# A change to a kernel

A Trainium2 kernel in raw Bass. Each change is traced through the code before it is run; then its result is given, and at the end why.

## The inputs

From the reference program:

~~~python
D_MODEL = 1024
BATCH = 1
SEQ = 512
DEPTH = 1
HEAD_DIM = 64
N_FOX_HEADS = 8
N_SB_HEADS = 8
FOX_WIDTH = N_FOX_HEADS * HEAD_DIM
SB_WIDTH = N_SB_HEADS * HEAD_DIM
MIX_WIDTH = FOX_WIDTH + SB_WIDTH
IN_COLS = 3 * FOX_WIDTH + 3 * SB_WIDTH + N_FOX_HEADS
Q_BLOCK = 128
N_MEM = 256
N_MEM_HEADS = 4
MEM_HEAD_DIM = D_MODEL // N_MEM_HEADS
D_FF = ((8 * D_MODEL // 3 + 255) // 256) * 256
CONV_WIDTH = 3
EPS = 1e-6
DEPTH_2 = 2
CHUNK = 64
N_A = DEPTH_2 // 2
N_B = DEPTH_2 - N_A
GMLP_BLOCK = 128
GATE_DIM = 2 * D_MODEL
A_GROUPS = 8
A_GROUP_DIM = GATE_DIM // A_GROUPS
B_HEADS = 8
QK_NOPE = 128
QK_ROPE = 64
V_HEAD = 128
Q_LORA = 384
KV_LORA = 256
ROPE_THETA = 10000.0
D_FF_2 = 4 * D_MODEL
_drawn_inputs = setup_inputs
def setup_inputs(seed=0):
    out = dict(first_inputs(seed))
    for name, value in second_inputs(seed + 1).items():
        if name != "x":
            out[name + "_2"] = value
    return out
def setup_inputs(seed=0):
    import zlib
    import numpy as np
    out = dict(_drawn_inputs(seed))
    spreads = {}
    factors = {'fox_out_g': 4.748,
     'sb_out_g': 4.637,
     'xattn_norm_g': 8.0,
     'mem_norm_g': 8.0,
     'ffn_norm_g': 4.35,
     'conv_b': 4.477,
     'a_ln_v_g_2': 4.817,
     'a_ln_v_b_2': 8.0,
     'b_q_norm_g_2': 8.0,
     'kv_src_norm_g_2': 4.44,
     'kv_a_norm_g_2': 3.653}
    for name, (base, spread) in spreads.items():
        noise = np.random.default_rng([zlib.crc32(name.encode()), seed]).standard_normal(out[name].shape)
        drawn = base * np.exp(spread * noise) if base else spread * noise
        out[name] = __import__('jax').numpy.asarray(drawn.astype(out[name].dtype))
    for name, factor in factors.items():
        out[name] = (out[name] * factor).astype(out[name].dtype)
    return out
~~~

## The kernel

This version passes the check below. Parts that the changes do not touch are left out, as marked.

~~~python
from contextlib import ExitStack
import numpy as np
import concourse.bass as bass
from concourse import mybir
F32 = mybir.dt.float32
F32R = mybir.dt.float32r
I32 = mybir.dt.int32
ALU = mybir.AluOpType
ACT = mybir.ActivationFunctionType
AX = mybir.AxisListType
P = 128
S = 512
D = 1024
KT = D // P
TT = S // P
# ... lines 16 to 24 left out
NOPE, ROPE, VH = 128, 64, 128
# ... lines 26 to 33 left out
VECTORS = [
# ... lines 35 to 37 left out
    [("a_ln_v_g_2", 16), ("a_ln_v_b_2", 16), ("b_q_norm_g_2", 3), ("kv_src_norm_g_2", 8),
     ("kv_a_norm_g_2", 2), ("final_norm_g_2", 8)],
# ... lines 40 to 119 left out
def build(nc, w, out):
# ... lines 121 to 123 left out
    with ExitStack() as ctx:
        def sb(name, shape, dt=F32):
            return ctx.enter_context(nc.sbuf_tensor(name, shape, dt))
        def sem(name):
            return ctx.enter_context(nc.semaphore(name))
# ... lines 129 to 138 left out
        ones = sb("ones", [P, P])
# ... lines 140 to 152 left out
        x_stage, mem_stage = at(0, TT, D), at(14336, MT, D)
# ... lines 154 to 156 left out
        x_squares, mem_squares = at(4096, TT, D), at(10240, MT, D)
        sq, sq_normed = at(0, KT, S), at(4096, KT, S)
        fox_q, fox_k, fox_v = at(0, 8, S), at(4096, 8, S), at(8192, TT, S)
        sb_k, mixed = at(4096, 4, S), at(10240, TT, S)
        squared, row_stats = at(19456, S), at(19968, 80)
        mem_k, mem_v, sb_v = at(12288, KT, NMEM), at(6144, MT, D), at(14336, TT, S)
# ... lines 163 to 170 left out
        gm_v, gm_u = at(0, TT, GATE), at(8192, 16, S)
# ... lines 172 to 174 left out
        mla_q, mla_k, mla_v, mla_qr = at(0, 8, S), at(4096, 8, S), at(8192, TT, 1024), at(12288, 8, S)
# ... lines 176 to 178 left out
        y_final, out_stage = at(4096, KT, S), at(8192, TT, D)
        OUT_PIECES = [(half, t) for half in range(2) for t in range(TT)]
# ... lines 181 to 187 left out
        bank = [ctx.enter_context(nc.psum_tensor(f"bank{i}", [P, S], F32)) for i in range(8)]
        tile_bank, s_bank, pt_bank, o_bank = bank[0:4], bank[4:6], bank[6], bank[7]
        col_bank, stat_bank, f_bank = pt_bank, o_bank, s_bank[1]
# ... lines 191 to 204 left out
        consts = sem("consts")
        masks_ready = sem("masks_ready")
        mla_ones = sem("mla_ones")
        mla_masked = sem("mla_masked")
        w_loaded = [sem("w_loaded0"), sem("w_loaded1")]
        w_hi_done = sem("w_hi_done")
        w_split = sem("w_split")
        w_split_pool = sem("w_split_pool")
        tile_full = sem("tile_full")
        tile_taken = sem("tile_taken")
        vec_t = sem("vec_t")
        hi_done = sem("hi_done")
        h_ready = sem("h_ready")
        g_ready = sem("g_ready")
        sq_done = sem("sq_done")
        acc_ready = sem("acc_ready")
        stat_full = sem("stat_full")
        std_done = sem("std_done")
        diag_ready = sem("diag_ready")
        spread_full = sem("spread_full")
        rows_ready = sem("rows_ready")
        own = sem("own")
        act_own = sem("act_own")
        act_out = sem("act_out")
        t_made = sem("t_made")
        s_full = sem("s_full")
        s_max = sem("s_max")
        s_taken = sem("s_taken")
        p_ready = sem("p_ready")
        pt_full = sem("pt_full")
        pt_taken = sem("pt_taken")
        pv_done = sem("pv_done")
        o_taken = sem("o_taken")
        c_ready = sem("c_ready")
        c_loaded = sem("c_loaded")
# ... lines 240 to 245 stand in the diff
        out_scalar = sem("out_scalar")
        stored = sem("stored")
        def cols_view(t, slot):
            return t[:, slot, :].rearrange("p (k n) -> p k n", n=COLS)
        def rows_view(t, slot):
            return t[:, slot, :].rearrange("p (k n) -> p k n", k=2)
        def quarter_view(t, slot):
            return t[:, slot, :].rearrange("p (k n) -> p k n", k=4)
        def gain(name, i=0):
            c = COLUMN[name] + i
            return vec[:, c:c + 1]
        def out_banks(tiles):
            four = [tile_bank[(tiles + q) % 4] for q in range(4)]
            return four + [s_bank[0], s_bank[1], o_bank, four[0]]
        UNITS = [(h, i) for h in range(8) for i in range(TT)]
        BLOCKS = [(h, i) for i in range(TT) for h in range(HEADS)]
        KEYS_AT = [s for s in range(16) for _ in range(2)]
        SB_VALUES_AT = range(16, 32)
        MEM_VALUES_AT = [s for s in range(8) for _ in range(2)] + list(range(8, 24))
        TURN_AT = (4, 8)
        MIX_AT = range(26, 34)
        MEM_UNITS = [(h, i) for h in range(MEM_HEADS) for i in range(TT)]
        FOX_PIECES, SB_PIECES = (5, 6, 9, 10, 13, 14, 18, 20, 27, 28, 33, 34), (1, 2, 5, 6, 10, 12, 18, 20, 27, 29)
        MEM_PIECES, MLA_PIECES = (2, 3, 13, 14, 17, 18), (5, 6, 21, 22, 29, 30)
        GATED_HI = [g_hi[:, 0:4, :], h_hi[:, 0:4, :], h_hi[:, 4:8, :], g_hi[:, 0:4, :]]
        GATED_LO = [g_lo[:, 0:4, :], h_lo[:, 0:4, :], h_lo[:, 4:8, :], g_lo[:, 0:4, :]]
        GROUP = {"fox": HEADS, "sb": HEADS, "mem": 2, "mla": TT}
        def keys(kind, i):
            return NMEM if kind == "mem" else P * (i + 1)
        CHUNKS, ENDS, LOADS = [], [], []
        passed, loads = 0, [0, 0]
        stream, NOT_SHARED = weight_stream(w)
        for item in stream:
            passed += item[1]
            if item[0] != "tiles":
# ... lines 281 to 289 left out
        def split_piece(c, j):
            size, _, _, used = CHUNKS[c]
            at = slice(j * size // PIECES, (j + 1) * size // PIECES)
# ... lines 293 to 298 left out
        def _(sp):
# ... lines 300 to 314 left out
            for k in range(4):
# ... lines 316 to 318 left out
                cut = slice(512 * half, 512 * half + 512)
                sp.dma_start(out.rearrange("(t p) n -> p t n", p=P)[:, t:t + 2, cut], out_stage[:, t:t + 2, cut])\
# ... lines 321 to 323 left out
        def _(pool):
            def in_turn(n, ins):
                ins.then_inc(consts, 1)
# ... lines 327 to 329 left out
            in_turn(2, G.memset(ones[:], 1.0))
# ... lines 331 to 374 left out
        def _(pe):
            chunk, tile, h_n, g_n, stats = Count(), Count(), Count(), Count(), Count()
# ... lines 377 to 381 left out
            def next_bank():
                if tile.n >= 4:
                    pe.wait_ge(tile_taken, tile.n - 3)
                return tile_bank[tile.n % 4]
            def full(last):
                last.then_inc(tile_full, 1)
# ... lines 388 to 398 left out
            def h_tiles(n=KT, first=0, cut=slice(0, S)):
                return [(h_hi[:, first + k, cut], h_lo[:, first + k, cut]) for k in range(n)]
            def mem_tiles(cut=slice(0, NMEM)):
                views = [t[:].rearrange("p a b -> p (a b)").rearrange("p (k n) -> p k n", n=NMEM) for t in (g_hi, g_lo)]
                return [(views[0][:, k, cut], views[1][:, k, cut]) for k in range(KT)]
            def w_tiles(n, cut, view=cols_view):
                slot = chunk.n % 2
                return [(view(w_hi, slot)[:, k, cut], view(w_lo, slot)[:, k, cut]) for k in range(n)]
            def by_feature(tiles=2, moving=None, arrive=None, n_tokens=S, first=0, pair=False):
                wait_chunk()
                for j in range(first, tiles):
                    dst = next_bank()[:, 0:n_tokens]
                    full(split_sum(dst, w_tiles(KT, slice(P * j, P * j + P)), moving or h_tiles(),
# ... lines 412 to 414 left out
            def token_part(first, half, t, ks, arrive=None):
                if t == 0 and ks[0] == 0:
                    wait_chunk()
                if half == 0 and ks[0] == 0:
                    pe.wait_ge(tile_taken, first + t - 3)
                for k in ks:
                    if arrive is not None and t == 0:
                        pe.wait_ge(h_ready, arrive + 4 * half + k + 1)
                    (a_hi, a_lo), = h_tiles(1, 4 * half + k, slice(P * t, P * t + P))
                    b_hi, b_lo = w_tiles(4, slice(0, 512), quarter_view)[k]
                    dst = tile_bank[(first + t) % 4][:]
# ... lines 426 to 430 left out
                if t == TT - 1 and ks[-1] == 3:
                    chunk.n += 1
            def by_token(arrive=None, between=lambda: None, at_part=(0, TT - 1)):
                first = tile.n
                for half in range(2):
                    for t in range(TT):
# ... lines 437 to 439 left out
            def back(granule, tiles=range(KT), in_h=False):
# ... lines 441 to 451 left out
                for n in tiles:
                    dst = next_bank()
                    full(split_sum(dst[:], w_tiles(2, slice(P * n, P * n + P), rows_view), moving))
                if tiles[-1] == KT - 1:
                    chunk.n += 1
            def down():
# ... lines 458 to 460 left out
                for k in range(4):
                    pe.wait_ge(g_ready, g_n.n + k + 1)
                    for n in range(4):
                        if k == 0:
                            pe.wait_ge(tile_taken, first + n - 3)
                        last = split_sum(tile_bank[(first + n) % 4][:], w_tiles(4, slice(P * n, P * n + P), quarter_view),
# ... lines 467 to 472 left out
                for n in range(4):
                    dst = next_bank()
                    full(split_sum(dst[:], w_tiles(4, slice(P * n, P * n + P), quarter_view), moving))
                chunk.n += 1
            def stat(acc, tokens=S, by_col=False, bank=stat_bank):
                pe.wait_ge(acc_ready, stats.n + 1)
                if group.n:
                    pe.wait_ge(o_taken, group.n)
                if stats.n:
                    pe.wait_ge(std_done, stats.n)
                if bank is not None:
                    last = nc.tensor.matmul(bank[:, 0:tokens], ones[:], acc, start=True, stop=True)
                for t in range(tokens // P if by_col else 0):
                    last = nc.tensor.matmul(col_bank[:, t:t + 1], acc[:, P * t:P * t + P], ones[:, 0:1],
                                            start=True, stop=True)
                last.then_inc(stat_full, 1)
                stats.n += 1
            def attention(kind, units, scores, values, n_after=lambda s: None, v_tiles=0, late=lambda s: 0):
# ... lines 491 to 494 left out
                for s in range(n + 3):
                    if s < n:
                        u = first + s
                        if s == 0 or late(s - 1) != late(s):
                            pe.wait_ge(tile_taken, v_end - v_tiles - late(s))
# ... lines 500 to 503 left out
                    if 0 <= s - 3 < n:
# ... lines 505 to 507 left out
                        if s == 3 and v_tiles:
                            pe.wait_ge(tile_taken, v_end)
# ... lines 510 to 529 left out
            def several(ops):
                for j, (dst, a, b, first, last) in enumerate(ops):
                    ins = nc.tensor.matmul(dst, a, b, start=first, stop=last)
                return ins
            def keep_busy(n):
                for _ in range(n):
                    nc.tensor.matmul(tile_bank[3][:, 0:P], ones[:], ones[:], start=True, stop=True)
# ... lines 537 to 544 left out
            def spread(n, dst, src):
                pe.wait_ge(diag_ready, n)
                nc.tensor.matmul(dst, ones[:], src, start=True, stop=True).then_inc(spread_full, 1)
            def turn_x(n):
# ... lines 549 to 554 left out
                for t in range(TT):
# ... lines 556 to 564 left out
            def mem_keys(piece):
# ... lines 566 to 568 left out
                dst = next_bank()[:, 0:NMEM] if quarter == 0 else tile_bank[tile.n % 4][:, 0:NMEM]
                last = split_sum(dst, w_tiles(KT, slice(P * j, P * j + P)), mem_tiles(),
# ... lines 571 to 575 left out
            def mem_values_of(piece):
# ... lines 577 to 579 left out
                b = next_bank() if piece % 8 == 0 else tile_bank[tile.n % 4]
                last = split_sum(b[:, COLS * t:COLS * t + COLS], mem_tiles(slice(P * t, P * t + P)),
                                 w_tiles(KT, slice(0, COLS)), part=range(2 * quarter, 2 * quarter + 2))
# ... lines 583 to 585 left out
            def turn_mixed(n):
                b = next_bank()
                for t in range(TT):
# ... lines 589 to 601 left out
            def first_part(n, k):
# ... lines 603 to 606 left out
                cut = slice(P * n, P * n + P)
                stationary = [tuple(quarter_view(v, q // 4)[:, q % 4, cut] for v in (w_hi, w_lo)) for q in range(KT)]
                return split_sum(tile_bank[n][:], stationary, h_tiles(), part=range(k, k + 1))
# ... lines 610 to 624 left out
            spread(2, col_bank[:, 0:NMEM], diag_mem)
# ... lines 626 to 628 left out
            split_sum(f_bank[:], w_tiles(KT, slice(0, P)), h_tiles()).then_inc(f_full, 1)
# ... lines 630 to 641 left out
            def first_queries(ks):
                if ks[0] == 0:
                    wait_chunk()
                dst = next_bank() if ks[0] == 0 else tile_bank[tile.n % 4]
                last = split_sum(dst[:], w_tiles(KT, slice(0, P)), h_tiles(), part=ks)
# ... lines 647 to 674 left out
            def of_fox(half, piece):
                n, ks = piece // 2, range(2 * (piece % 2), 2 * (piece % 2) + 2)
                if piece == 0:
                    wait_chunk()
                    pe.wait_ge(tile_taken, fox_end)
                dst = next_bank() if piece % 2 == 0 else tile_bank[tile.n % 4]
                last = split_sum(dst[:], w_tiles(4, slice(P * n, P * n + P), quarter_view), h_tiles(4), part=ks)
# ... lines 682 to 696 left out
            for k in range(4):
                pe.wait_ge(tile_taken, sb_end - 3 + k)
                for n in range(4):
                    if k == 0:
                        pe.wait_ge(tile_taken, first + n - 3)
                    last = split_sum(tile_bank[(first + n) % 4][:], w_tiles(4, slice(P * n, P * n + P), quarter_view),
# ... lines 703 to 707 left out
            for n in range(4):
                dst = next_bank()
                full(split_sum(dst[:], w_tiles(4, slice(P * n, P * n + P), quarter_view), moving))
# ... lines 711 to 713 left out
            stat(sq[:, 0, :])
# ... lines 715 to 729 left out
            stat(sq[:, 0, :])
# ... lines 731 to 736 left out
            def two_stats():
                pe.wait_ge(acc_ready, stats.n + 2)
                pe.wait_ge(std_done, stats.n)
                for j, acc in enumerate((sq[:, 0, :], sq_normed[:, 0, :])):
                    for t in range(TT):
                        last = nc.tensor.matmul(col_bank[:, TT * j + t:TT * j + t + 1], acc[:, P * t:P * t + P],
                                                ones[:, 0:1], start=True, stop=True)
                last.then_inc(stat_full, 2)
                stats.n += 2
# ... lines 746 to 759 left out
            for half in range(2):
# ... lines 761 to 763 left out
                full(nc.tensor.matmul(b[:], ones[:], ws_t[:, 4 * half:4 * half + 4, :], start=True, stop=True))
# ... lines 765 to 768 left out
            def spatial(n):
                for c in range(4):
                    b = next_bank()
                    for t in range(TT):
# ... lines 773 to 775 left out
            def out_half(n, half):
                wait_chunk()
                for c in range(4):
                    dst = next_bank()
                    for k in range(4):
                        if half == 0 and c == 0:
                            pe.wait_ge(g_ready, g_n.n + k + 1)
                        last = split_sum(dst[:], w_tiles(4, slice(P * c, P * c + P), quarter_view),
# ... lines 784 to 797 left out
            def mlp():
                by_feature(arrive=h_n.n)
                h_n.n += KT
                stat(sq[:, 0, :])
# ... lines 802 to 810 left out
            stat(sq[:, 0, :])
# ... lines 812 to 814 left out
            stat(lat_sq[:, 0, :])
# ... lines 816 to 824 left out
            for p in range(4):
                wait_chunk()
                slot = chunk.n % 2
                views = [t[:, slot, 0:1152].rearrange("p (k n) -> p k n", n=384) for t in (w_hi, w_lo)]
                for j in (2, 0, 1):
                    dst = next_bank()
                    full(split_sum(dst[:], [(views[0][:, k, P * j:P * j + P], views[1][:, k, P * j:P * j + P])
                                            for k in range(3)], h_tiles(3)))
                chunk.n += 1
                halves_swapped(1 + p)
                if p == 1:
                    stat(lat_sq[:, 3, :], by_col=True, bank=None)
            spread(5, stat_bank[:], diag_kv)
            pe.wait_ge(h_ready, h_n.n + 2)
            h_n.n += 2
            for c in range(2):
                wait_chunk()
                for h in range(4):
                    dst = next_bank()
                    full(split_sum(dst[:], w_tiles(2, slice(256 * h, 256 * h + P), rows_view), h_tiles(2, 3)))
                slot = chunk.n % 2
                vals = [tuple(rows_view(t, slot)[:, k, :].rearrange("p (h n) -> p h n", n=256)[:, :, P:256]
                              for t in (w_hi, w_lo)) for k in range(2)]
                for t in range(TT):
                    dst = next_bank()
                    full(split_sum(dst[:].rearrange("p (h n) -> p h n", n=P),
                                   h_tiles(2, 3, slice(P * t, P * t + P)), vals))
                chunk.n += 1
            def mla_scores(h, i, dst):
                n = P * (i + 1)
                return several([(dst, mla_q[:, h, P * i:P * i + P], mla_k[:, h, 0:n], True, False),
                                (dst, mla_qr[:, h, P * i:P * i + P], rope_k[h % 2][:, 0:n], False, True)])
            def mla_values(h, i, pt):
                return several([(o_bank[:, P * i:P * i + P], mla_v[:, k, P * h:P * h + P],
                                 pt[:, P * k:P * k + P], k == 0, k == i) for k in range(i + 1)])
            attention("mla", UNITS, mla_scores, mla_values,
                      lambda s: back((s - 12) // 8, [(s - 12) % 8]) if s >= 12 else None, v_tiles=4)
# ... lines 862 to 874 stand in the diff
                    last = nc.tensor.transpose(out_banks(tile.n)[q][:, P * n:P * n + P],
                                               y_final[:, 4 * half + n, P * t:P * t + P], ident[:])
                last.then_inc(out_full, 1)
        @block.vector
        def _(dve):
            V = nc.vector
            tile, hi_n, g_n, mine, stats, acts, made = (Count() for _ in range(7))
            sq_n, unit, group = Count(), Count(), Count()
            def keep_order(ins):
                ins.then_inc(own, 1)
                mine.n += 1
            def settle():
                dve.wait_ge(own, mine.n)
            low_n = Count()
            def split_low(pieces=PIECES):
                for _ in range(pieces):
                    if low_n.n < PIECES * len(CHUNKS):
                        c, j = low_n.n // PIECES, low_n.n % PIECES
                        low_n.n += 1
                        if j == 0 or not SHARED[c]:
                            hi, lo, src = split_piece(c, j)
                            dve.wait_ge(w_hi_done, PIECES * c + j + 1)
                            V.tensor_tensor(lo, src, hi.bitcast(F32), ALU.subtract).then_inc(w_split, 1)
            def take(fn):
                dve.wait_ge(tile_full, tile.n + 1)
                b = tile_bank[tile.n % 4]
                fn(b).then_inc(tile_taken, 1)
                tile.n += 1
            def low_half(lo, hi, src, scale, ready):
                dve.wait_ge(hi_done, hi_n.n + 1)
                hi_n.n += 1
                if scale is None:
                    V.tensor_tensor(lo, src, hi.bitcast(F32), ALU.subtract).then_inc(ready, 1)
                else:
                    V.scalar_tensor_tensor(lo, src, scale, hi.bitcast(F32), ALU.mult, ALU.subtract).then_inc(ready, 1)
            def lo_h(n, name):
                g = mix0_gain[:, n:n + 1] if name == "final, mix0" else gain(name, n)
# ... lines 912 to 919 left out
            def sum_squares(s, n_tiles):
# ... lines 921 to 923 left out
                while n > 1:
                    m = n // 2
                    ins = V.tensor_tensor(s[:, 0:m, :], s[:, 0:m, :], s[:, n - m:n, :], ALU.add)
                    n -= m
                    if n > 1:
                        keep_order(ins)
                        settle()
                ins.then_inc(acc_ready, 1)
            def finish_rstd(row, col=None):
                stats.n += 1
                dve.wait_ge(std_done, stats.n)
# ... lines 935 to 938 left out
            def put_on_diagonal(dst, col, n=TT):
# ... lines 940 to 943 left out
            def back_tile(n):
                take(lambda b: V.tensor_tensor(x[:, n, :], b[:], x[:, n, :], ALU.add))
# ... lines 946 to 970 left out
            def attention(kind, units, out_group, between):
                n, per = len(units), GROUP[kind]
                first = unit.n
                for s in range(n + 4):
                    if 0 <= s - 2 < n:
# ... lines 976 to 982 left out
                        elif kind == "sb":
# ... lines 984 to 1027 left out
            for j, (col, dst, n) in enumerate(((rstd_col[:, 0:4], diag_x, TT), (rstd_col[:, 4:6], diag_mem, MT))):
# ... lines 1029 to 1042 left out
            def head_queries(rows, then):
                for n in range(4):
                    def two_heads(b):
                        for j in range(2):
                            r = slice(HD * j, HD * j + HD)
# ... lines 1048 to 1052 left out
            def fox_keys(then):
                for n in range(4):
                    def two_heads(b):
                        for j in range(2):
                            r = slice(HD * j, HD * j + HD)
# ... lines 1058 to 1069 left out
            head_queries(lambda r: slice(0, HD), lambda n: split_low() if n == 1 else None)
# ... lines 1071 to 1074 left out
            V.tensor_scalar(f_z[0:8, :], f_z[0:8, :], b_forget[0:8], None, ALU.add).then_inc(t_made, 1)
            made.n += 1
            m_hi, m_lo = (t[:].rearrange("p a b -> p (a b)").rearrange("p (k n) -> p k n", n=NMEM) for t in (g_hi, g_lo))
            def lows_of_mem(pair):
                for n in (2 * pair, 2 * pair + 1):
                    low_half(m_lo[:, n, :], m_hi[:, n, :], mem_t[:, n, :], gain("mem_norm_g", n), h_ready)
            def beside_keys(n):
# ... lines 1082 to 1087 left out
                if n == 0:
# ... lines 1089 to 1094 left out
                    V.tensor_tensor_scan(f_z[0:8, :], one_col[0:8].to_broadcast([8, S]), f_a[0:8, :], 0.0,
                                         ALU.mult, ALU.add).then_inc(c_ready, 1)
            fox_keys(beside_keys)
            lows_of_mem(3)
            for t in range(TT):
# ... lines 1100 to 1115 left out
            def normed():
# ... lines 1117 to 1120 left out
                for t in range(TT):
                    ins = V.tensor_scalar(mixed[:, t, :], mixed[:, t, :], mix_rs[:, t:t + 1], None, ALU.mult)
                ins.then_inc(t_made, 1)
                made.n += 1
            def take_mixed(hi, lo, name, n):
                dve.wait_ge(hi_done, hi_n.n + 1)
                hi_n.n += 1
                take(lambda b: V.scalar_tensor_tensor(lo[:, n, :], b[:], gain(name, n), hi[:, n, :].bitcast(F32),
                                                      ALU.mult, ALU.subtract))
            def beside_fox(s):
# ... lines 1131 to 1133 left out
                for t in range(TT):
# ... lines 1135 to 1165 left out
            sum_squares(sq, KT)
# ... lines 1167 to 1193 left out
            sum_squares(sq, KT)
# ... lines 1195 to 1201 left out
            def gated(pair):
                def w_col(name, j):
                    return gain(name, 2 * pair + (j % 2) + 22 * (j // 2))
                for j in range(4):
                    acts.n += 1
                    dve.wait_ge(act_out, acts.n)
                    keep_order(V.scalar_tensor_tensor(conv_y[:, j, :], conv_u[:, j, 1:S + 1], w_col("conv_w1", j),
                                                      conv_y[:, j, :], ALU.mult, ALU.add))
                for j in range(4):
                    dve.wait_ge(own, mine.n - 3 + j)
                    V.scalar_tensor_tensor(conv_y[:, j, :], conv_u[:, j, 0:S], w_col("conv_w0", j),
                                           conv_y[:, j, :], ALU.mult, ALU.add).then_inc(t_made, 1)
# ... lines 1214 to 1243 left out
            sum_squares(sq, KT)
# ... lines 1245 to 1247 left out
            keep_order(V.tensor_tensor(both, of_x, col_bank[:, TT:2 * TT], ALU.mult))
# ... lines 1249 to 1256 left out
            def gate_values(n):
                for t in range(TT):
# ... lines 1259 to 1266 left out
            dve.wait_ge(tile_taken, tile.n)
# ... lines 1268 to 1273 left out
            for t in range(TT):
# ... lines 1275 to 1289 left out
            for t in range(TT):
                ins = V.tensor_scalar(gm_v[:, t, :], gm_v[:, t, :], ln_mv[:, t, 0:1], ln_std[:, t:t + 1],
                                      ALU.subtract, ALU.mult)
                if t < TT - 1:
# ... lines 1294 to 1296 left out
            ins.then_inc(gm_ready, 1)
            for n in range(5, 14):
# ... lines 1299 to 1301 left out
                if n < 5 + KT:
                    V.scalar_tensor_tensor(x[:, n - 5, :], x[:, n - 5, :], gain("final_norm_g", n - 5),
                                           rstd[:, 0, :], ALU.mult, ALU.mult)
            def spatial_biases(n):
                for j in range(4):
                    keep_order(V.scalar_tensor_tensor(bias_of[j][:, 0, :], ws_sum[:, 2 * n + j // 2, :],
                                                      gain("a_ln_v_b_2", 4 * n + j), bs_all[:, 2 * n + j // 2, :],
                                                      ALU.mult, ALU.add))
                settle()
            def take_spatial(n):
                lows_done()
                for j in range(4):
                    take(lambda b: V.scalar_tensor_tensor(
                        t_four[:, j, :].rearrange("p (t n) -> p t n", n=P), b[:].rearrange("p (t n) -> p t n", n=P),
                        gain("a_ln_v_g_2", 4 * n + j), bias_of[j].to_broadcast([P, TT, P]), ALU.mult, ALU.add))
            def times_u(n, j):
                dve.wait_ge(tile_taken, spatial_end + j - 3)
# ... lines 1319 to 1362 left out
            def rope_angles(step):
                if step == 0:
                    for j in range(2):
                        rows = slice(64 - 64 * j, 128 - 64 * j)
                        V.memset(rope_k[j][rows, :], MASKED).then_inc(mla_ones, 1)
                        V.memset(rope_k[1 - j][rows, :], 1.0).then_inc(mla_ones, 1)
                if step >= 3:
                    j = step - 3
                    rows = slice(64 - 64 * j, 128 - 64 * j)
# ... lines 1372 to 1383 left out
                elif step == 1:
                    keep_order(V.tensor_scalar(turns, ang, 1.0 / (2 * np.pi), 12582912.0, ALU.mult, ALU.add))
# ... lines 1386 to 1388 left out
                elif step == 2:
                    c1 = 6.28125
                    c2 = 0.0019350051879882812
                    c3 = 2 * np.pi - c1 - c2
                    for c in (c1, c2, c3):
                        keep_order(V.scalar_tensor_tensor(ang, turns, -c, ang, ALU.mult, ALU.add))
                        settle()
                else:
                    y = turned[:, step - 3, :]
                    keep_order(V.tensor_scalar(y, ang, float(np.pi / 2) if step == 3 else phase, None, ALU.add))
                    settle()
                    keep_order(V.tensor_scalar(turns, y, float(np.pi), -2 * np.pi, ALU.is_gt, ALU.mult))
                    settle()
                    keep_order(V.tensor_tensor(y, y, turns, ALU.add))
                    settle()
                    V.tensor_scalar(y, y, 3.1415925, -3.1415925, ALU.min, ALU.max).then_inc(t_made, 1)
                    made.n += 1
            def mlp(following):
                sum_squares(sq, KT)
                split_low()
                finish_rstd(rstd[:, 0, :])
                def up(granule):
                    for j in range(2):
                        take(lambda b: V.scalar_tensor_tensor(r_buf[:, j, :], b[:], 0.0, rstd[:, 0, :],
                                                              ALU.max, ALU.mult))
                    for j in range(2):
                        lo_g(granule, j, t_buf[:, j, :])
                    split_low()
                up(0)
                up(1)
                for n in range(7):
                    down()
                    up(0)
                    if following and n < 5:
                        rope_angles(n)
                    up(1)
# ... lines 1425 to 1440 stand in the diff
            mlp("mix1")
            sum_squares(sq, KT)
            split_low()
            for n in range(4):
                low_half(g_lo[:, n, :], g_hi[:, n, :], x[:, n, :], gain("kv_src_norm_g_2", n), h_ready)
            finish_rstd(rstd[:, 0, :])
            for n in range(3):
                take(scaled(lat_q[:, n, :], rstd[:, 0, :]))
                if n == 1:
                    split_low()
            for n in range(4, KT):
                lo_h(n, "kv_src_norm_g_2")
            split_low()
            for n in range(3):
                low_half(h_lo[:, n, :], h_hi[:, n, :], lat_q[:, n, :], gain("b_q_norm_g_2", n), h_ready)
            sum_squares(lat_sq[:, 0:3, :], 3)
            for n in range(2):
                take(scaled(lat_kv[:, n, :], rstd[:, 0, :]))
            split_low()
            acts.n += 2
            dve.wait_ge(act_out, acts.n)
            def rotated(n, tables, others=lambda: None):
                settle()
                dve.wait_ge(rope_copied, n + 1)
                take(lambda b: V.tensor_tensor(rope_a, b[:], tables[0], ALU.mult))
                others()
                take(lambda b: V.tensor_tensor(rope_b, b[:], tables[1], ALU.mult))
                dve.wait_ge(tile_taken, tile.n)
            scale = (NOPE + ROPE) ** -0.5
            finish_rstd(rstd[:, 1, :])
            for j, table in enumerate((rope_cos, rope_sin)):
                keep_order(V.scalar_tensor_tensor(rope_q[:, j, :], table, scale, rstd[:, 1, :], ALU.mult, ALU.mult))
            rotated(0, (rope_cos, rope_sin))
            keep_order(V.tensor_tensor(rope_a, rope_a, rope_b, ALU.add))
            settle()
            for j in range(2):
                r = slice(ROPE * j, ROPE * j + ROPE)
                keep_order(V.tensor_tensor(rope_k[j][r, :], rope_a[r, :], rstd[r, 0, :], ALU.mult))
            split_low()
            for p in range(4):
                rotated(1 + p, (rope_q[:, 0, :], rope_q[:, 1, :]), lambda: [take(scaled(mla_q[:, 2 * p + j, :], rstd[:, 1, :], scale)) for j in range(2)])
                for j in range(2):
                    r = slice(ROPE * j, ROPE * j + ROPE)
                    keep_order(V.tensor_tensor(mla_qr[r, 2 * p + j, :], rope_a[r, :], rope_b[r, :], ALU.add))
                if p == 0:
                    sum_squares(lat_sq[:, 3:5, :], 2)
                    for n in range(2):
                        low_half(h_lo[:, 3 + n, :], h_hi[:, 3 + n, :], lat_kv[:, n, :], gain("kv_a_norm_g_2", n),
# ... lines 1489 to 1494 left out
            for c in range(2):
                for h in range(4):
                    take(scaled(mla_k[:, 4 * c + h, :], rstd_kv))
                for t in range(TT):
# ... lines 1499 to 1518 left out
            stats.n += 1
            dve.wait_ge(std_done, stats.n)
# ... lines 1521 to 1529 left out
        def _(act):
            A = nc.scalar.activation
            tile, hi_n, made, stats, acts, unit = (Count() for _ in range(6))
# ... lines 1533 to 1541 left out
            def split_high(pieces=PIECES):
                for _ in range(pieces):
                    if high_n.n < PIECES * len(CHUNKS):
# ... lines 1545 to 1548 left out
                        elif j == 0:
                            act.wait_ge(w_loaded[c % 2], LOADS[c])
                            if c >= 2:
                                act.wait_ge(tile_full, ENDS[c - 2])
                        A(hi, src, ACT.Copy).then_inc(w_hi_done, 1)
                        high_n.n += 1
            def beside(steps):
                return lambda s: split_high(1) if s + 1 in steps else None
            def taken(n=1):
                tile.n += n
                act.wait_ge(tile_taken, tile.n)
            def squares(s, n, src):
                A(s[:, n, :], src, ACT.Square).then_inc(sq_done, 1)
            def high_half(dst, src, scale=1.0):
                A(dst, src, ACT.Copy, scale=scale).then_inc(hi_done, 1)
                hi_n.n += 1
            def prep(n, name, s=None):
                if name == "final, mix0":
                    high_half(h_hi[:, n, :], x[:, n, :], mix0_gain[:, n:n + 1])
                elif name:
                    high_half(h_hi[:, n, :], x[:, n, :], gain(name, n))
                squares(sq if s is None else s, n, x[:, n, :])
                if not name:
                    A(y_final[:, n, :], x[:, n, :], ACT.Copy, scale=gain("final_norm_g_2", n)).then_inc(y_ready, 1)
            def root(row, col, row_src, col_src, width):
                stats.n += 1
                act.wait_ge(stat_full, stats.n)
                if row is not None:
                    ins = A(row, row_src, ACT.Sqrt, scale=1.0 / width, bias=eps_t)
                if col is not None:
                    ins = A(col, col_src, ACT.Sqrt, scale=1.0 / width, bias=eps_t)
                ins.then_inc(std_done, 1)
            def back(last=False, name=None):
                if not last:
                    tile.n += KT
                    split_high()
                    return
                for n in range(KT):
                    taken()
                    if n == 6:
                        act.wait_ge(tile_full, tile.n + 1)
                    prep(n, name)
# ... lines 1591 to 1597 stand in the diff
                        tile.n += 1
                    if n == 3:
                        split_high()
                act.wait_ge(tile_full, tile.n)
                then()
                split_high()
            def hi_g(granule, from_t=True):
                for j in range(2):
                    if from_t:
                        made.n += 1
                        act.wait_ge(t_made, made.n)
                    high_half(g_hi[:, 2 * (granule % 2) + j, :], t_buf[:, j, :])
            def attention(kind, units, n_after=lambda s: None, n_group=lambda g: None):
                n, per = len(units), GROUP[kind]
                first = unit.n
                for s in range(n + 4):
                    if 0 <= s - 2 < n:
                        u = first + s - 2
                        h, i = units[s - 2]
                        nk = keys(kind, i)
                        act.wait_ge(pt_full, u + 1)
                        if u >= 2:
                            act.wait_ge(pv_done, u - 1)
                        A(prob_t[:, u % 2, 0:nk], pt_bank[:, 0:nk], ACT.Copy).then_inc(pt_taken, 1)
                    if s < n:
                        u = first + s
                        h, i = units[s]
                        nk = keys(kind, i)
                        if kind == "sb":
                            act.wait_ge(s_full, u + 1)
                        else:
                            act.wait_ge(s_max, u + 1 - (0 if kind == "fox" else len(BLOCKS)))
                        if u >= 2:
                            act.wait_ge(pt_full, u - 1)
                        src, dst = s_bank[u % 2][:, 0:nk], prob[:, u % 2, 0:nk]
                        if kind == "sb":
                            A(dst, src, ACT.Sigmoid)
                            A(keep[:, u % 2, 0:nk], src, ACT.Sigmoid, scale=-1.0).then_inc(s_taken, 1)
                        else:
                            total = row_sums[:, u:u + 1] if kind == "fox" else row_sum[:, u % 2:u % 2 + 1]
                            A(dst, src, ACT.Exp, bias=neg_max[:, u % 2:u % 2 + 1], accum_out=total).then_inc(s_taken, 1)
# ... lines 1639 to 1643 left out
            def take_row(n, row, b):
                act.wait_ge(spread_full, n)
                A(row, b, ACT.Copy).then_inc(rows_ready, 1)
            def token_squares(unused, stage, k, col, done):
                A(unused[:, k, :], stage[:, k, :], ACT.Square, accum_out=rstd_col[:, col + k:col + k + 1]).then_inc(done, 1)
            def token_root(col, done, n):
                act.wait_ge(done, n)
                A(col, col, ACT.Sqrt, scale=1.0 / D, bias=eps_t).then_inc(first_std, 1)
            A(rstd_col[:, 11:12], eps_t, ACT.Copy)
            split_high(1)
            act.wait_ge(own, 1)
            for n in range(KT):
                act.wait_ge(x_copied, n + 1)
                high_half(h_hi[:, n, :], x[:, n, :], gain("attn_norm_g", n))
# ... lines 1658 to 1664 left out
            token_root(rstd_col[:, 0:4], x_squared, TT)
# ... lines 1666 to 1671 left out
            take_row(2, rstd[:, 1, 0:NMEM], col_bank[:, 0:NMEM])
# ... lines 1673 to 1676 left out
            A(f_a[0:8, :], f_z[0:8, :], ACT.Abs).then_inc(act_own, 1)
            act.wait_ge(act_own, 1)
            A(f_a[0:8, :], f_a[0:8, :], ACT.Exp, scale=-1.0).then_inc(act_own, 1)
            act.wait_ge(act_own, 2)
            A(f_a[0:8, :], f_a[0:8, :], ACT.Ln, bias=one_col[0:8]).then_inc(act_out, 1)
            acts.n += 1
            for n in range(4):
# ... lines 1684 to 1686 left out
                for k in (2 * n, 2 * n + 1):
                    taken()
                    high_half(m_hi[:, k, :], mem_t[:, k, :], gain("mem_norm_g", k))
            tile.n += 4
            split_high()
            def squares_of_group(first_group, steps):
                def fn(s):
                    if s >= 11 and (s - 4) % HEADS == HEADS - 1:
                        g = (s - 4) // HEADS
                        act.wait_ge(o_taken, first_group + g + 1)
                        A(squared, mixed[:, g, :], ACT.Square, accum_out=mix_ss[:, g:g + 1]).then_inc(act_own, 1)
# ... lines 1698 to 1700 left out
            def mixed_root(n):
                act.wait_ge(act_own, n)
                A(mix_rs, mix_ss, ACT.Sqrt, scale=1.0 / 512, bias=eps_t).then_inc(act_out, 1)
                acts.n += 1
            def high_of_mixed(hi, name, n):
                act.wait_ge(tile_full, tile.n + 1)
                A(hi[:, n, :], tile_bank[tile.n % 4][:], ACT.Copy, scale=gain(name, n)).then_inc(hi_done, 1)
# ... lines 1708 to 1712 left out
            tile.n += KT + TT
# ... lines 1714 to 1738 left out
            def mem_split(g):
                if g % 2:
                    act.wait_ge(o_taken, start_group + g + 1)
                    if g // 2 >= 2:
                        act.wait_ge(tile_full, start_tile + 8 * (g // 2 - 1))
# ... lines 1744 to 1749 left out
            def up(granule):
                for j in range(4):
                    if j % 2:
                        split_high()
                    taken()
                    c = 2 * granule + (j % 2) + 22 * (j // 2)
                    A(conv_y[:, j, :], conv_u[:, j, 2:], ACT.Identity, scale=gain("conv_w2", c),
                      bias=gain("conv_b", c)).then_inc(act_out, 1)
                    acts.n += 1
                made.n += 4
                for j in range(2):
                    act.wait_ge(t_made, made.n - 3 + j)
                    A(conv_s[:, j, :], conv_y[:, j, :], ACT.Silu).then_inc(act_out, 1)
# ... lines 1763 to 1779 left out
            for n in range(KT):
                A(sq_normed[:, n, :], x[:, n, :], ACT.Square, scale=gain("final_norm_g", n)).then_inc(sq_done, 1)
            root(None, rstd_col[:, 0:4], None, col_bank[:, 0:4], D)
# ... lines 1783 to 1785 left out
            def gelu_values(n):
                for t in range(TT):
                    if t in (0, 3):
                        split_high()
                    taken()
                    v = gm_v[:, t, 512 * n:512 * n + 512]
                    A(v, v, ACT.Gelu).then_inc(act_out, 1)
                    acts.n += 1
            def gelu_u(n):
                A(gm_u[:, n, :], gm_u[:, n, :], ACT.Gelu).then_inc(act_out, 1)
# ... lines 1796 to 1804 left out
            taken(2)
            made.n += 1
            act.wait_ge(t_made, made.n)
            A(ln_std, ln_std, ACT.Sqrt, bias=eps_t).then_inc(act_out, 1)
            acts.n += 1
            split_high()
            for n in range(14):
                if n >= 3 and n % 2:
                    split_high()
                if n >= 2:
                    taken()
# ... lines 1816 to 1823 left out
            for n in (14, 15):
                if n == 15:
                    split_high()
                taken()
# ... lines 1828 to 1835 left out
            def mlp(following):
                root(rstd[:, 0, :], None, stat_bank[:], None, D)
                def up(granule):
                    for j in range(2):
                        taken()
                        A(t_buf[:, j, :], r_buf[:, j, :], ACT.Square)
                        A(g_hi[:, 2 * (granule % 2) + j, :], r_buf[:, j, :], ACT.Square).then_inc(hi_done, 1)
# ... lines 1843 to 1846 left out
                for n in range(7):
# ... lines 1848 to 1850 left out
                    if following and n == 5:
                        for j, table in enumerate((rope_cos, rope_sin)):
                            made.n += 1
                            act.wait_ge(t_made, made.n)
                            A(table, turned[:, j, :], ACT.Sin).then_inc(act_out, 1)
# ... lines 1856 to 1859 left out
            for n in range(4):
                high_half(g_hi[:, n, :], x[:, n, :], gain("kv_src_norm_g_2", n))
            root(rstd[:, 0, :], None, stat_bank[:], None, D)
            split_high()
            taken(3)
            for n in range(4, KT):
                high_half(h_hi[:, n, :], x[:, n, :], gain("kv_src_norm_g_2", n))
            split_high()
            for n in range(3):
                high_half(h_hi[:, n, :], lat_q[:, n, :], gain("b_q_norm_g_2", n))
            for n in range(3):
                squares(lat_sq, n, lat_q[:, n, :])
            for n in range(2):
                taken()
                squares(lat_sq, 3 + n, lat_kv[:, n, :])
            split_high()
            def copy_rope(n):
                act.wait_ge(tile_full, tile.n + 1)
                A(rope_raw[:, n % 2, :], tile_bank[tile.n % 4][:], ACT.Copy).then_inc(rope_copied, 1)
# ... lines 1879 to 1882 left out
            for n in range(2):
                high_half(h_hi[:, 3 + n, :], lat_kv[:, n, :], gain("kv_a_norm_g_2", n))
            for p in range(4):
                copy_rope(1 + p)
                tile.n += 4
                if p == 2:
                    root(None, rstd_col[:, 8:12], None, col_bank[:, 0:4], KV_LORA)
# ... lines 1890 to 1894 left out
            def mla_split(g):
                if g % 2:
                    act.wait_ge(o_taken, start_group_2 + g + 1)
                    if g // 2 >= 2:
                        act.wait_ge(tile_full, start_tile_2 + 8 * (g // 2 - 1))
# ... lines 1900 to 1905 left out
            root(None, rstd_col[:, 0:4], None, col_bank[:, 0:4], D)
            made.n += 1
            act.wait_ge(t_made, made.n)
            for q in range(1, len(OUT_PIECES), 2):
                half, t = OUT_PIECES[q]
                act.wait_ge(out_full, q + 1)
                A(out_stage[:, t, 512 * half:512 * half + 512], out_banks(tile.n)[q][:], ACT.Copy,
                  scale=rstd_col[:, t:t + 1]).then_inc(out_scalar, 1)
# ... lines 1914 to 1947 left out
~~~

## The check

Each version is built for the chip and then run in the instruction-level simulator with its race detector on. The run must end, and the outputs must be finite and agree with the reference within bounds. A version can fail by a data race, a semaphore race, a deadlock, NaN or inf, wrong values, a read of memory that it has not written, or a refusal by the build. The simulator fills memory that was never written with NaN and refuses most reads of bytes that still belong to an earlier tile.

## Change 1, to the kernel above

~~~diff
--- before.py
+++ after.py
@@ -240,6 +240,7 @@
         q_filled = sem("q_filled")
         gm_ready = sem("gm_ready")
         y_ready = sem("y_ready")
+        last_sq = sem("last_sq")
         rope_copied = sem("rope_copied")
         out_full = sem("out_full")
         out_vector = sem("out_vector")
@@ -862,13 +863,25 @@
             back(2, [7])
             back(3)
             mlp()
+            def last_stat():
+                pe.wait_ge(acc_ready, stats.n + 1)
+                pe.wait_ge(std_done, stats.n)
+                for t in range(TT):
+                    nc.tensor.matmul(col_bank[:, t:t + 1], sq[:, 0, P * t:P * t + P], ones[:, 0:1], start=(t == 0), stop=False)
+                for t in range(TT):
+                    if t % 2 == 0:
+                        pe.wait_ge(last_sq, t // 2 + 1)
+                    last = nc.tensor.matmul(col_bank[:, t:t + 1], sq[:, KT - 1, P * t:P * t + P], ones[:, 0:1],
+                                            start=False, stop=(t == TT - 1))
+                last.then_inc(stat_full, 1)
+                stats.n += 1
             for q, (half, t) in enumerate(OUT_PIECES):
                 if t == 0:
                     pe.wait_ge(y_ready, 4 * half + 4)
                 if q < 4:
-                    pe.wait_ge(tile_taken, tile.n - 3 + q)
+                    pe.wait_ge(tile_taken, tile.n - 3 + q + (q == 3))
                 elif q == 4:
-                    stat(sq[:, 0, :], by_col=True, bank=None)
+                    last_stat()
                 elif q == 7:
                     pe.wait_ge(out_vector, 1)
                 for n in range(4):
@@ -1425,16 +1438,21 @@
                 if following:
                     down(following)
                     return
-                for n in range(KT):
+                for n in range(KT - 1):
                     back_tile(n)
                     if n >= 2:
                         add_squares(n - 1)
-                add_squares(KT - 1)
+                add_squares(KT - 2)
+                dve.wait_ge(tile_full, tile.n + 1)
+                for cut in (slice(0, 256), slice(256, 512)):
+                    ins = V.tensor_tensor(x[:, KT - 1, cut], tile_bank[tile.n % 4][:, cut], x[:, KT - 1, cut], ALU.add)
+                    ins.then_inc(tile_taken, 1)
+                tile.n += 1
             def add_squares(n):
                 dve.wait_ge(sq_done, sq_n.n + n + 1)
                 settle()
                 ins = V.tensor_tensor(sq[:, 0, :], sq[:, 0, :], sq[:, n, :], ALU.add)
-                if n < KT - 1:
+                if n < KT - 2:
                     keep_order(ins)
                 else:
                     ins.then_inc(acc_ready, 1)
@@ -1591,7 +1609,13 @@
                 split_high()
             def down(last=False, name=None, then=lambda: None):
                 for n in range(KT):
-                    if last:
+                    if last and not name and n == KT - 1:
+                        for j in range(2):
+                            cut = slice(256 * j, 256 * j + 256)
+                            taken()
+                            A(sq[:, n, cut], x[:, n, cut], ACT.Square).then_inc(last_sq, 1)
+                        A(y_final[:, n, :], x[:, n, :], ACT.Copy, scale=gain("final_norm_g_2", n)).then_inc(y_ready, 1)
+                    elif last:
                         taken()
                         prep(n, name)
                     else:
~~~

### Trace

1. The diff, hunk by hunk.
 - Semaphores: one new name, `last_sq`.
 - PE: new `last_stat()`, which writes `col_bank` (bank 6) columns 0 to 3 from `sq[:, 0]` and `sq[:, 7]`, waits `acc_ready`, `std_done` and `last_sq`, and increments `stat_full`. The wait of piece q == 3 on `tile_taken` rises by one, and `stat(...)` at q == 4 becomes `last_stat()`.
 - DVE, last `down`: tiles 0 to 6 go through `back_tile`; tile 7 is added in two halves of 256 columns, each incrementing `tile_taken`. `add_squares` now ends at n = 6.
 - ACT `down`: for the last, nameless pass, n == 7 calls `taken()` twice, squares two halves with `last_sq`, then writes `y_final[:, 7]`.

2. PSUM flags in `last_stat`. First pass: t = 0 has start=True, t = 1 to 3 have start=False. Does column 1 accumulate onto stale data? The Trainium skill's PSUM page says that a first matmul clears the written bits of the whole 2 KiB bank over the quadrants written. The output has 128 partitions (stationary `acc[:, 128 columns]`), so all four quadrants are cleared. Column 0 gets its bit; columns 1 to 3 are clear and are overwritten. The second pass has start=False for all four and adds. The operands are SBUF reads and a PSUM write, legal for TensorE. This closes.

3. Earlier users of bank 6. The old `stat` waited `o_taken` and `std_done`. The new one keeps `std_done` at `stats.n`, but drops the `o_taken` wait. `bank=None` meant the old call did not write `o_bank`, and the previous `stat(sq[:, 0, :])` inside `mlp` already waited `o_taken` on the same PE queue. Closed by that earlier wait.

4. Data for `last_stat`. `sq[:, 0]` is complete when `add_squares(6)` increments `acc_ready`. Loop on DVE: n = 2 calls `add_squares(1)`, n = 6 calls `add_squares(5)`, then the explicit `add_squares(KT - 2)` is n = 6, whose test `n < KT - 2` fails, so it increments `acc_ready`. It waits `sq_done` for `sq_n.n + 7`; ACT gives seven through `prep` for n = 0 to 6. `sq[:, 7]` comes from ACT: PE waits `last_sq` 1 before t = 0 and 1 (columns 0 to 255), and 2 before t = 2 and 3 (columns 256 to 511). Ranges and counts agree.

5. DVE tile counts. Let T be the tile count before the last eight tiles. PE makes T + 8 in all, and DVE's wait `dve.wait_ge(tile_full, tile.n + 1)` for tile 7 is T + 8. DVE increments `tile_taken` seven times, then twice: T + 9 in total. DVE itself does `tile.n += 1`, so it ends at T + 8. Each half reads its own columns of the bank and of `x`, with no overlap between the halves.

6. PE waits on the new totals. With PE's `tile.n` = T + 8, q = 0 waits T + 5, q = 1 waits T + 6, q = 2 waits T + 7, and q = 3 waits T + 8 + 1 = T + 9, which is both halves of tile 7. Bank `tile_bank[(T + 8 + 3) % 4]` is tile 7's bank, so the wait matches the owner. Closed.

7. ACT waits on `tile_taken`. `taken()` is `tile.n += n` followed by `act.wait_ge(tile_taken, tile.n)`. Trips n = 0 to 6 wait T + 1 to T + 7. Trip n = 7: j = 0 makes `tile.n` = T + 8, the first half; j = 1 makes it T + 9, the second half. Both are reached. `y_final[:, 7]` follows on the same engine after both halves of `x` are ready. `y_ready` still reaches 8.

8. ACT's counter after the loop. It now stands at T + 9, and nothing in the hunk takes one off. Does anything use it as a tile number? Directly after the loop, `down` ends with `act.wait_ge(tile_full, tile.n)`. Its indentation puts it outside the `for n` loop and inside `down`, so it runs on this pass also. It now asks for `tile_full` >= T + 9.

9. Can `tile_full` reach T + 9? It is incremented by `full(last)` in PE. After `mlp()` the PE program has `last_stat` (increments `stat_full`) and the output pieces, which end in `last.then_inc(out_full, 1)`. Neither increments `tile_full`. So the total stays at T + 8.

10. Might ACT's counter have started below PE's, leaving slack of one? ACT later reads `out_banks(tile.n)[q]`, and PE writes `out_banks(tile.n)[q]` with its own counter. The version before the change needs the two to agree modulo 4. ACT's count ahead is excluded, because `tile_taken` then ended at T + 8. Behind by four would let `taken()` pass four tiles before `x[:, n]` is written, so a race on `x` would have stood in the passing version. So the counters are equal, and the wait is for one tile too many. Lines 1856 to 1859 hold the end of ACT's `mlp`; they come around or after the call, and the wait itself lies within the printed body of `down`.

11. What follows from the stuck ACT queue. ACT never reaches `root(None, rstd_col[:, 0:4], ...)`, so `std_done` is not incremented. DVE waits `dve.wait_ge(std_done, stats.n)` before its output pieces, and those stores depend on it. PE waits `out_vector` 1 at q == 7. No engine remains that could raise `tile_full`. The run cannot end.

12. Remaining place: even past that wait, ACT's `out_banks(tile.n)` with T + 9 would pick the next bank for odd q below 4 (q = 1 would read the bank that PE filled for q = 2), and for q = 7 `four[0]` would differ as well. This would be a second fault, from the same counter, but it lies after the wait of step 8 on the in-order ACT queue and is never reached.

13. Weighing. The accumulate flags, the `last_sq` counts, the halves and PE's raised wait all hold. ACT counts tile 7 twice, because `taken()` serves as both a count of increments and a tile number, and the closing `tile_full` wait can never be met. It is certain on every schedule, and no race was found ahead of it. The forecast is a hang at the end of the last ACT `down`.

Verdict before the run: it deadlocks (chance of passing: 3 in 100).

### Result

The version deadlocked.

~~~text
DeadlockException: Deadlock detected!
simulate(): machine quiescent with 14 timeline(s) still parked — deadlock:
  Core 0: ACT is stuck at I-16653 (EventSemaphore, just before kernel.py:1597): tile_full (Sem126) is 547 and must be >= 548. Everything found on this core that adds to it has run; PE I-11143 (Matmult, kernel.py:398) is the last in program order.
  Core 0: PL is stuck at I-16678 (EventSemaphore, just after kernel.py:374): barrier_Pool_Activation_PE_DVE_SP_gather (Sem96) is 0 and must be >= 4. ACT I-16669 (Drain, just after kernel.py:1936) would add 1, but comes 8 instructions after I-16653, where ACT is stuck; 3 more instructions would add to it.
  Core 0: SP is stuck at I-480 (EventSemaphore, just before kernel.py:321): out_vector (Sem159) is 0 and must be >= 1. DVE I-14412 (TensorScalarPtr, kernel.py:1545) would add 1, but comes 2 instructions after I-14409, where DVE is stuck; 3 more instructions would add to it.
  Core 0: PE is stuck at I-11191 (Matmult, kernel.py:888): out_vector (Se
~~~

## Trying a fix

Step 8 found this, with step 9: ACT's wait for `tile_full` >= 548 is T + 9, against 547 tiles made. A repair must still wait for both `tile_taken` increments of tile 7 while counting one tile; that also cures the bank choice of step 12.

~~~diff
--- before.py
+++ after.py
@@ -1613,5 +1613,6 @@
                         for j in range(2):
                             cut = slice(256 * j, 256 * j + 256)
-                            taken()
+                            tile.n += 1 - j
+                            act.wait_ge(tile_taken, tile.n + j)
                             A(sq[:, n, cut], x[:, n, cut], ACT.Square).then_inc(last_sq, 1)
                         A(y_final[:, n, :], x[:, n, :], ACT.Copy, scale=gain("final_norm_g_2", n)).then_inc(y_ready, 1)
~~~

With T = 539, the halves wait for `tile_taken` 547 and 548, while ACT's `tile.n` stops at 547. The closing `tile_full` wait is then met, and `out_banks(tile.n)` names the same banks on PE and ACT. DVE's two increments still guard both halves of `x`. The main risk is a fault hidden behind the hang, in the mixed start flags of `last_stat` or its dropped `o_taken` wait; both look sound in the printed code. Chance of passing: 88 in 100.

The patched version passed the check.

The pass confirms that ACT can wait for both halves of tile 7 and count one tile; the patched version was not run on a chip. The patch cures the fault and gives up nothing: the split add, `last_sq` and `last_stat()` stay, and it adds no order. The mixed start flags and the dropped `o_taken` wait passed only together with the rest. No other printed place needs mending.

## Why change 1 failed

A wait for at least a count can end only if the increments that the program holds add up to that count. `taken()` makes one number serve as the awaited count and as the tile number, which is sound while each tile gives exactly one `tile_taken` increment. Before the change the last tile did, so the closing `tile_full` wait could be met. The Trainium skill's page on debugging hangs names unsatisfiable semaphore waits as a cause of hangs, so a chip would hang too (not run).

The trace in hindsight. The trace's forecast of a deadlock was right. Step 8 decided it, by following ACT's `tile.n` past the loop to the `tile_full` wait, and step 9 bounded the semaphore. Step 10 argued that the two counters start equal, though many lines that advance them are left out; the shortfall of exactly one bears it out. Step 3 rests on `mlp()` having waited `o_taken` after the last attention, which the printed order supports. Step 12's second fault, the shifted `out_banks(tile.n)`, is absent from the patched version, where ACT ends at T + 8. That version's pass supports steps 2 to 7 in the simulator only.

To carry over. When one tile's release is split into several semaphore increments, check every counter that serves both as the awaited value and as a tile number, and follow it to each of its later uses, after the loop too.
